# Order of the feed-forward norm's PE transposes, with the hand-off of hF to PE in two halves

A Trainium2 kernel in raw Bass, reviewed for correctness before it was run.

## The reference

~~~python
import math
import jax, jax.numpy as jnp
from jax import lax
import numpy as np
D_MODEL = 1024
BATCH = 1
SEQ = 512
DEPTH = 2
MEM_LEN = 256
RMS_EPS = 1e-6
POOL_GROUPS = 4
POOL_GROUP_W = D_MODEL // 16
POOL_W = POOL_GROUPS * POOL_GROUP_W
POOL_WINDOWS = (2, 4, 8, 16)
MOBA_HEADS = 4
MOBA_HD = D_MODEL // 16
MOBA_W = MOBA_HEADS * MOBA_HD
MOBA_BLOCK = 256
MOBA_TOPK = 3
MOBA_Q_CHUNK = 16
ROPE_THETA = 500000.0
ROPE_DIMS = MOBA_HD // 4
DN_HEADS = 8
DN_HD = D_MODEL // 16
DN_W = DN_HEADS * DN_HD
DN_CONV = 4
DN_CHUNK = 64
N_BRANCH = 3
OFF_POOL = 0
OFF_MOBA = OFF_POOL + POOL_W
OFF_DN_QKV = OFF_MOBA + 3 * MOBA_W
OFF_DN_BETA = OFF_DN_QKV + 3 * DN_W
OFF_DN_ALPHA = OFF_DN_BETA + DN_HEADS
OFF_DN_Z = OFF_DN_ALPHA + DN_HEADS
OFF_GATE = OFF_DN_Z + DN_W
IN_COLS = OFF_GATE + N_BRANCH * D_MODEL
XA_HEADS = 4
XA_HD = D_MODEL // 8
XA_W = XA_HEADS * XA_HD
DENSE_FF = 2816
N_EXPERTS = 8
MOE_TOPK = 2
EXPERT_FF = DENSE_FF // 2
N_DENSE = (DEPTH + 1) // 2
N_MOE = DEPTH // 2
kernel_name = "hybrid_pool_moba_gdn_moe_block"
def rmsnorm(x, g):
    x32 = x.astype(jnp.float32)
    y = x32 * lax.rsqrt(jnp.mean(x32 * x32, axis=-1, keepdims=True) + RMS_EPS)
    return (y * g.astype(jnp.float32)).astype(x.dtype)
def l2norm(x):
    x32 = x.astype(jnp.float32)
    return x32 * lax.rsqrt(jnp.sum(x32 * x32, axis=-1, keepdims=True) + RMS_EPS)
def partial_rope(x, positions):
    half = ROPE_DIMS // 2
    inv_freq = jnp.power(ROPE_THETA, -jnp.arange(half, dtype=jnp.float32) * 2.0 / ROPE_DIMS)
    ang = positions.astype(jnp.float32)[:, :, None] * inv_freq
    cos = jnp.cos(ang)[:, :, None, :].astype(x.dtype)
    sin = jnp.sin(ang)[:, :, None, :].astype(x.dtype)
    x1 = x[..., :half]
    x2 = x[..., half:ROPE_DIMS]
    return jnp.concatenate([x1 * cos - x2 * sin, x2 * cos + x1 * sin, x[..., ROPE_DIMS:]], axis=-1)
def pool_mixer(p, pool_w, pool_scale):
    B, S, _ = p.shape
    pg = p.reshape(B, S, POOL_GROUPS, POOL_GROUP_W).astype(jnp.float32)
    cs = jnp.cumsum(pg, axis=1)
    t1 = jnp.arange(1, S + 1, dtype=jnp.float32)
    outs = []
    for gi, w in enumerate(POOL_WINDOWS):
        c = cs[:, :, gi]
        lagged = jnp.pad(c, ((0, 0), (w, 0), (0, 0)))[:, :S]
        count = jnp.minimum(t1, float(w))[None, :, None]
        outs.append((c - lagged) / count - pg[:, :, gi])
    pooled = jnp.stack(outs, axis=2).astype(p.dtype)
    mixed = jnp.einsum('bsgc,gcd->bsgd', pooled, pool_w)
    return mixed.reshape(B, S, POOL_W) * pool_scale
def moba_attention(q, k, v):
    B, S, H, hd = q.shape
    nb = -(-S // MOBA_BLOCK)
    s_pad = nb * MOBA_BLOCK
    topk = min(MOBA_TOPK, nb)
    pad = ((0, 0), (0, 0), (0, s_pad - S), (0, 0))
    qh = jnp.pad(q.transpose(0, 2, 1, 3), pad)
    kb = jnp.pad(k.transpose(0, 2, 1, 3), pad).reshape(B, H, nb, MOBA_BLOCK, hd)
    vb = jnp.pad(v.transpose(0, 2, 1, 3), pad).reshape(B, H, nb, MOBA_BLOCK, hd)
    kbar = jnp.mean(kb.astype(jnp.float32), axis=3)
    scale = hd ** -0.5
    bi = jnp.arange(B)[:, None, None, None]
    hi = jnp.arange(H)[None, :, None, None]
    blk_ids = jnp.arange(nb)
    def chunk(ci):
        start = ci * MOBA_Q_CHUNK
        c = start // MOBA_BLOCK
        qc = lax.dynamic_slice_in_dim(qh, start, MOBA_Q_CHUNK, axis=2)
        gate = jnp.einsum('bhqd,bhnd->bhqn', qc.astype(jnp.float32), kbar)
        gate = jnp.where(blk_ids < c, gate, -jnp.inf)
        _, idx = lax.top_k(gate, topk)
        valid = idx < c
        kg = kb[bi, hi, idx]
        vg = vb[bi, hi, idx]
        s_sel = jnp.einsum('bhqd,bhqknd->bhqkn', qc, kg).astype(jnp.float32) * scale
        s_sel = jnp.where(valid[..., None], s_sel, -jnp.inf)
        s_sel = s_sel.reshape(B, H, MOBA_Q_CHUNK, topk * MOBA_BLOCK)
        k_own = lax.dynamic_index_in_dim(kb, c, axis=2, keepdims=False)
        v_own = lax.dynamic_index_in_dim(vb, c, axis=2, keepdims=False)
        s_own = jnp.einsum('bhqd,bhnd->bhqn', qc, k_own).astype(jnp.float32) * scale
        qpos = start + jnp.arange(MOBA_Q_CHUNK)
        kpos = c * MOBA_BLOCK + jnp.arange(MOBA_BLOCK)
        s_own = jnp.where(kpos[None, :] <= qpos[:, None], s_own, -jnp.inf)
        p = jax.nn.softmax(jnp.concatenate([s_sel, s_own], axis=-1), axis=-1).astype(q.dtype)
        p_sel = p[..., :topk * MOBA_BLOCK].reshape(B, H, MOBA_Q_CHUNK, topk, MOBA_BLOCK)
        p_own = p[..., topk * MOBA_BLOCK:]
        return (jnp.einsum('bhqkn,bhqknd->bhqd', p_sel, vg)
                + jnp.einsum('bhqn,bhnd->bhqd', p_own, v_own))
    out = lax.map(chunk, jnp.arange(s_pad // MOBA_Q_CHUNK))
    out = out.transpose(1, 0, 3, 2, 4).reshape(B, s_pad, H, hd)[:, :S]
    return out.reshape(B, S, H * hd)
def short_conv(x, w):
    S = x.shape[1]
    K = w.shape[0]
    xp = jnp.pad(x, ((0, 0), (K - 1, 0), (0, 0)))
    y = w[0] * xp[:, :S]
    for j in range(1, K):
        y = y + w[j] * xp[:, j:j + S]
    return y
def gated_delta_rule(q, k, v, g, beta):
    B, H, S, dk = q.shape
    dv = v.shape[-1]
    C = DN_CHUNK
    nc = S // C
    def chunks(t):
        return t.reshape(t.shape[:2] + (nc, C) + t.shape[3:])
    q, k, v, g, beta = chunks(q), chunks(k), chunks(v), chunks(g), chunks(beta)
    G = jnp.cumsum(g, axis=-1)
    tril = jnp.tril(jnp.ones((C, C), dtype=bool))
    strict = jnp.tril(jnp.ones((C, C), dtype=bool), -1)
    decay = jnp.exp(jnp.where(tril, G[..., :, None] - G[..., None, :], -jnp.inf))
    kbeta = k * beta[..., None]
    a = jnp.where(strict, jnp.einsum('bhnid,bhnjd->bhnij', kbeta, k) * decay, 0.0)
    lhs = a + jnp.eye(C, dtype=jnp.float32)
    rhs = jnp.concatenate([v * beta[..., None], kbeta * jnp.exp(G)[..., None]], axis=-1)
    sol = lax.linalg.triangular_solve(lhs, rhs, left_side=True, lower=True, unit_diagonal=True)
    u = sol[..., :dv]
    w = sol[..., dv:]
    aqk = jnp.einsum('bhnid,bhnjd->bhnij', q, k) * decay
    q_dec = q * jnp.exp(G)[..., None]
    g_last = G[..., -1]
    k_dec = k * jnp.exp(g_last[..., None] - G)[..., None]
    def step(state, xs):
        u_c, w_c, qd_c, aqk_c, kd_c, gl_c = xs
        v_new = u_c - jnp.einsum('bhcd,bhde->bhce', w_c, state)
        o_c = (jnp.einsum('bhcd,bhde->bhce', qd_c, state)
               + jnp.einsum('bhij,bhje->bhie', aqk_c, v_new))
        state = state * jnp.exp(gl_c)[..., None, None] + jnp.einsum('bhcd,bhce->bhde', kd_c, v_new)
        return state, o_c
    xs = (jnp.moveaxis(u, 2, 0), jnp.moveaxis(w, 2, 0), jnp.moveaxis(q_dec, 2, 0),
          jnp.moveaxis(aqk, 2, 0), jnp.moveaxis(k_dec, 2, 0), jnp.moveaxis(g_last, 2, 0))
    _, o = lax.scan(step, jnp.zeros((B, H, dk, dv), jnp.float32), xs)
    return jnp.moveaxis(o, 0, 2).reshape(B, H, S, dv)
def deltanet_mixer(qkv, b_raw, a_raw, z, conv_w, a_log, dt_bias, norm_g):
    B, S, _ = qkv.shape
    qkv = jax.nn.silu(short_conv(qkv, conv_w))
    qkv = qkv.reshape(B, S, 3, DN_HEADS, DN_HD).transpose(2, 0, 3, 1, 4)
    q = l2norm(qkv[0]) * (DN_HD ** -0.5)
    k = l2norm(qkv[1])
    v = qkv[2].astype(jnp.float32)
    beta = jax.nn.sigmoid(b_raw.astype(jnp.float32)).transpose(0, 2, 1)
    g = -jnp.exp(a_log.astype(jnp.float32)) * jax.nn.softplus(
        a_raw.astype(jnp.float32) + dt_bias.astype(jnp.float32))
    g = g.transpose(0, 2, 1)
    o = gated_delta_rule(q, k, v, g, beta).transpose(0, 2, 1, 3)
    o = o * lax.rsqrt(jnp.mean(o * o, axis=-1, keepdims=True) + RMS_EPS) * norm_g.astype(jnp.float32)
    o = o * jax.nn.silu(z.astype(jnp.float32).reshape(B, S, DN_HEADS, DN_HD))
    return o.reshape(B, S, DN_W).astype(z.dtype)
def memory_cross_attention(h, mem_n, wq, wkv, wo):
    B, S, _ = h.shape
    M = mem_n.shape[1]
    q = (h @ wq).reshape(B, S, XA_HEADS, XA_HD)
    kv = (mem_n @ wkv).reshape(B, M, 2, XA_HEADS, XA_HD)
    s = jnp.einsum('bshd,bmhd->bhsm', q, kv[:, :, 0]).astype(jnp.float32) * (XA_HD ** -0.5)
    p = jax.nn.softmax(s, axis=-1).astype(h.dtype)
    o = jnp.einsum('bhsm,bmhd->bshd', p, kv[:, :, 1]).reshape(B, S, XA_W)
    return o @ wo
def swiglu(h, w_gate_up, w_down):
    gate, up = jnp.split(h @ w_gate_up, 2, axis=-1)
    return (jax.nn.silu(gate) * up) @ w_down
def moe_ffn(h, router, w_gate_up, w_down):
    B, S, D = h.shape
    hf = h.reshape(B * S, D)
    logits = (hf @ router).astype(jnp.float32)
    top_logit, top_idx = lax.top_k(logits, MOE_TOPK)
    top_w = jax.nn.softmax(top_logit, axis=-1)
    combine = jnp.sum(jax.nn.one_hot(top_idx, N_EXPERTS, dtype=jnp.float32) * top_w[..., None], axis=1)
    combine = combine.astype(h.dtype)
    y = jnp.zeros_like(hf)
    for e in range(N_EXPERTS):
        y = y + combine[:, e:e + 1] * swiglu(hf, w_gate_up[e], w_down[e])
    return y.reshape(B, S, D)
def setup_inputs(seed: int = 0) -> dict:
    f32 = jnp.float32
    ks = iter(jax.random.split(jax.random.key(seed), 40))
    def nrm(shape, scale):
        return jax.random.normal(next(ks), shape, f32) * scale
    def gain(shape):
        return 1.0 + nrm(shape, 0.02)
    x = nrm((BATCH, SEQ, D_MODEL), 1.0)
    mem = nrm((BATCH, MEM_LEN, D_MODEL), 1.0)
    positions = jnp.broadcast_to(jnp.arange(SEQ, dtype=jnp.int32)[None, :], (BATCH, SEQ))
    mix_norm_g = gain((DEPTH, D_MODEL))
    w_in = nrm((DEPTH, D_MODEL, IN_COLS), D_MODEL ** -0.5)
    pool_w = nrm((DEPTH, POOL_GROUPS, POOL_GROUP_W, POOL_GROUP_W), POOL_GROUP_W ** -0.5)
    pool_scale = 1.0 + nrm((DEPTH, POOL_W), 0.1)
    dn_conv_w = nrm((DEPTH, DN_CONV, 3 * DN_W), DN_CONV ** -0.5)
    dn_a_log = jnp.log(jax.random.uniform(next(ks), (DEPTH, DN_HEADS), f32, 1.0, 16.0))
    dt = jnp.exp(jax.random.uniform(next(ks), (DEPTH, DN_HEADS), f32, math.log(1e-3), math.log(1e-1)))
    dn_dt_bias = dt + jnp.log(-jnp.expm1(-dt))
    dn_norm_g = gain((DEPTH, DN_HD))
    w_up_pool = nrm((DEPTH, POOL_W, D_MODEL), POOL_W ** -0.5)
    w_up_moba = nrm((DEPTH, MOBA_W, D_MODEL), MOBA_W ** -0.5)
    w_up_dn = nrm((DEPTH, DN_W, D_MODEL), DN_W ** -0.5)
    w_out = nrm((DEPTH, D_MODEL, D_MODEL), D_MODEL ** -0.5)
    xa_norm_g = gain((DEPTH, D_MODEL))
    mem_norm_g = gain((DEPTH, D_MODEL))
    xa_wq = nrm((DEPTH, D_MODEL, XA_W), D_MODEL ** -0.5)
    xa_wkv = nrm((DEPTH, D_MODEL, 2 * XA_W), D_MODEL ** -0.5)
    xa_wo = nrm((DEPTH, XA_W, D_MODEL), XA_W ** -0.5)
    ffn_norm_g = gain((DEPTH, D_MODEL))
    dense_w_gate_up = nrm((N_DENSE, D_MODEL, 2 * DENSE_FF), D_MODEL ** -0.5)
    dense_w_down = nrm((N_DENSE, DENSE_FF, D_MODEL), DENSE_FF ** -0.5)
    moe_router = nrm((N_MOE, D_MODEL, N_EXPERTS), D_MODEL ** -0.5)
    moe_w_gate_up = nrm((N_MOE, N_EXPERTS, D_MODEL, 2 * EXPERT_FF), D_MODEL ** -0.5)
    moe_w_down = nrm((N_MOE, N_EXPERTS, EXPERT_FF, D_MODEL), EXPERT_FF ** -0.5)
    final_norm_g = gain((D_MODEL,))
    return {"x": x, "mem": mem, "positions": positions, "mix_norm_g": mix_norm_g, "w_in": w_in,
            "pool_w": pool_w, "pool_scale": pool_scale, "dn_conv_w": dn_conv_w, "dn_a_log": dn_a_log,
            "dn_dt_bias": dn_dt_bias, "dn_norm_g": dn_norm_g, "w_up_pool": w_up_pool,
            "w_up_moba": w_up_moba, "w_up_dn": w_up_dn, "w_out": w_out, "xa_norm_g": xa_norm_g,
            "mem_norm_g": mem_norm_g, "xa_wq": xa_wq, "xa_wkv": xa_wkv, "xa_wo": xa_wo,
            "ffn_norm_g": ffn_norm_g, "dense_w_gate_up": dense_w_gate_up, "dense_w_down": dense_w_down,
            "moe_router": moe_router, "moe_w_gate_up": moe_w_gate_up, "moe_w_down": moe_w_down,
            "final_norm_g": final_norm_g}
def reference(x, mem, positions, mix_norm_g, w_in, pool_w, pool_scale, dn_conv_w, dn_a_log,
              dn_dt_bias, dn_norm_g, w_up_pool, w_up_moba, w_up_dn, w_out, xa_norm_g, mem_norm_g,
              xa_wq, xa_wkv, xa_wo, ffn_norm_g, dense_w_gate_up, dense_w_down, moe_router,
              moe_w_gate_up, moe_w_down, final_norm_g):
    B, S, D = x.shape
    for layer in range(DEPTH):
        h = rmsnorm(x, mix_norm_g[layer])
        proj = h @ w_in[layer]
        p_in = proj[..., OFF_POOL:OFF_MOBA]
        mqkv = proj[..., OFF_MOBA:OFF_DN_QKV].reshape(B, S, 3, MOBA_HEADS, MOBA_HD)
        mq = partial_rope(mqkv[:, :, 0], positions)
        mk = partial_rope(mqkv[:, :, 1], positions)
        mv = mqkv[:, :, 2]
        dn_qkv = proj[..., OFF_DN_QKV:OFF_DN_BETA]
        dn_b = proj[..., OFF_DN_BETA:OFF_DN_ALPHA]
        dn_a = proj[..., OFF_DN_ALPHA:OFF_DN_Z]
        dn_z = proj[..., OFF_DN_Z:OFF_GATE]
        gates = jax.nn.sigmoid(proj[..., OFF_GATE:].astype(jnp.float32)).astype(x.dtype)
        gates = gates.reshape(B, S, N_BRANCH, D)
        y_pool = pool_mixer(p_in, pool_w[layer], pool_scale[layer]) @ w_up_pool[layer]
        y_moba = moba_attention(mq, mk, mv) @ w_up_moba[layer]
        y_dn = deltanet_mixer(dn_qkv, dn_b, dn_a, dn_z, dn_conv_w[layer], dn_a_log[layer],
                              dn_dt_bias[layer], dn_norm_g[layer]) @ w_up_dn[layer]
        merged = gates[:, :, 0] * y_pool + gates[:, :, 1] * y_moba + gates[:, :, 2] * y_dn
        x = x + merged @ w_out[layer]
        x = x + memory_cross_attention(rmsnorm(x, xa_norm_g[layer]), rmsnorm(mem, mem_norm_g[layer]),
                                       xa_wq[layer], xa_wkv[layer], xa_wo[layer])
        h = rmsnorm(x, ffn_norm_g[layer])
        if layer % 2 == 0:
            x = x + swiglu(h, dense_w_gate_up[layer // 2], dense_w_down[layer // 2])
        else:
            x = x + moe_ffn(h, moe_router[layer // 2], moe_w_gate_up[layer // 2], moe_w_down[layer // 2])
    return rmsnorm(x, final_norm_g)
_drawn_inputs = setup_inputs
def setup_inputs(seed=0):
    import zlib
    import numpy as np
    out = dict(_drawn_inputs(seed))
    spreads = {}
    factors = {'xa_norm_g': 7.218, 'mem_norm_g': 8.0, 'final_norm_g': 7.874, 'ffn_norm_g': 4.437}
    for name, (base, spread) in spreads.items():
        noise = np.random.default_rng([zlib.crc32(name.encode()), seed]).standard_normal(out[name].shape)
        drawn = base * np.exp(spread * noise) if base else spread * noise
        out[name] = __import__('jax').numpy.asarray(drawn.astype(out[name].dtype))
    for name, factor in factors.items():
        out[name] = (out[name] * factor).astype(out[name].dtype)
    return out
~~~

## The kernel before

This version passed the check below.

Parts that the change does not touch are left out, as marked.

~~~python
from contextlib import ExitStack
import numpy as np
import concourse.bass as bass
from concourse import mybir
F32 = mybir.dt.float32
F32R = mybir.dt.float32r
I32 = mybir.dt.int32
ALU = mybir.AluOpType
ACT = mybir.ActivationFunctionType
AX = mybir.AxisListType
P = 128
SEQ = 512
D = 1024
DEPTH = 2
MEM = 256
KT = D // P
TT = SEQ // P
RMS_EPS = 1e-6
POOL_WINDOWS = (2, 4, 8, 16)
HD = 64
PAIRS = 4
CH = 64
NC = SEQ // CH
MOBA_PAIRS = 2
XH = 4
FF = 1408
FT = FF // P
NE = 8
DENSE_PARTS = 2
CAP = 256
PASSES = SEQ // CAP
NQ = NE * PASSES
ST = CAP // P
UNIT = KT * P
PART_UNITS = 3 * FT + 1
HALF = UNIT // 2
MIX_UNITS = 2 + 2 + MOBA_PAIRS * 2 + PAIRS * 4 + KT * 4 + KT + 4 + XH * 2 + KT // 2
LEVELS = 6
ROPE_HALF = 8
ROPE_THETA = 500000.0
NEG = -1e30
MAGIC = 12582912.0
V_MIXG, V_XAG, V_MEMG, V_FFNG, V_FING = 0, 8, 16, 24, 32
V_CONV = 40
V_POOLS = 88
V_DNG = 90
V_ALOG = 91
V_DTB = 95
V_ROUTED = 99
V_PART = 100
V_NPART = V_PART + NE
NV = V_NPART + 1
C_ID, C_ONE, C_BONE, C_ROT, C_UB, C_VB = 0, 128, 256, 384, 512, 640
C_V64, C_U64, C_LOW, C_UPI, C_ID64, C_LV1 = 768, 832, 896, 960, 1024, 1088
C_LVT = 1152
C_CAUS = C_LVT + LEVELS * 64
C_CNT = C_CAUS + SEQ
C_FREQ = C_CNT + 2 * SEQ
C_RANK = C_FREQ + 1
C_EPS = C_RANK + NE
C_SU = C_EPS + 1
C_SLOT = C_SU + P
C_JPASS = C_SLOT + CAP
C_JPART = C_JPASS + NQ
C_JNUM = C_JPART + NQ
C_JLT = C_JNUM + NQ + 1
NCST = C_JLT + NQ * NQ
# ... lines 68 to 112 left out
def program(nc, x_t, mem_t, pos, cst, vec, wsm, wst, out_t):
    ctx = ExitStack()
    with ctx:
        def sb(name, shape, dt=F32):
            return ctx.enter_context(nc.sbuf_tensor(name, shape, dt))
        def sem(name):
            return ctx.enter_context(nc.semaphore(name))
        X = sb("X", [P, KT, SEQ])
        h_hi = sb("h_hi", [P, KT, SEQ], F32R)
        h_lo = sb("h_lo", [P, KT, SEQ], F32R)
        C = sb("C", [P, NCST])
        vecs = sb("vecs", [P, NV])
        NSM = 2 * P + KT * 16 + KT * NE
# ... lines 126 to 140 left out
        AR_COLS = 12900
        with ExitStack() as same:
            def first(name, shape, dt):
                return same.enter_context(nc.sbuf_tensor(name, shape, dt))
# ... lines 145 to 148 left out
        with ExitStack() as same:
# ... lines 150 to 152 left out
            PT = first("PT", [P, ST, SEQ], F32R)
        AR = sb("AR", [P, AR_COLS])
# ... lines 155 to 165 left out
        ps = ctx.enter_context(nc.psum_tensor("ps", [P, 8, SEQ], F32))
# ... lines 167 to 177 left out
        STEPS = [(h, t) for h in range(2) for t in range(TT)]
# ... lines 179 to 285 left out
        hg, hh = B_lo, B_hi
        def raw_of(s, turn, c=slice(0, UNIT)):
            return raw[:, bass.ds(turn * 2 + s, 1), c].rearrange("p a n -> p (a n)")
        GB = (6, 7, 2, 3, 4, 5, 6, 7)
        SB = (6, 7, 0, 1, 2, 3, 4, 5)
# ... lines 291 to 343 left out
        def _(pool):
            def rest(s, turn):
                pool.wait_ge(hi_full[s], 1).then_inc(hi_full[s], -1)
                nc.gpsimd.tensor_tensor(w_lo[:, s, :], raw_of(s, turn), w_hi[:, s, :].bitcast(F32),
                                        ALU.subtract).then_inc(pool_own, 1)
                pool.wait_ge(pool_own, 1).then_inc(pool_own, -1)
                pool.sem_inc(raw_free[s], 1)
# ... lines 351 to 353 left out
            with pool.Fori(0, DEPTH):
# ... lines 355 to 360 left out
                with pool.Fori(0, n_jobs) as j:
                    pool.wait_ge(dve_pool, 1).then_inc(dve_pool, -1)
                    pool.sem_inc(pool_dve, 1)
                    with pool.Fori(0, FT) as i:
                        turn = pool.snap((j + i + 1) % 2, min_val=0, max_val=1)
                        for half in range(2):
                            pool.wait_ge(high_full[1], 1).then_inc(high_full[1], -1)
                            c = slice(half * HALF, (half + 1) * HALF)
                            nc.gpsimd.tensor_tensor(w_lo[:, 1, c], raw_of(1, turn, c), w_hi[:, 1, c].bitcast(F32),
                                                    ALU.subtract).then_inc(pool_own, 1)
                            pool.wait_ge(pool_own, 1).then_inc(pool_own, -1)
                            pool.sem_inc(split_full[1] if half else first_full[1], 1)
# ... lines 373 to 375 left out
                        nc.gpsimd.tensor_tensor(t[:, CAP:2 * CAP], hid, t[:, 0:CAP].bitcast(F32),
                                                ALU.subtract).then_inc(pool_own, 1)
                        pool.wait_ge(pool_own, 1).then_inc(pool_own, -1)
                        pool.sem_inc(pool_dve, 1)
        @block.tensor
        def _(pe):
# ... lines 382 to 406 left out
            def gather(alone=False):
                for f in range(KT):
# ... lines 409 to 412 left out
                    for h, part in enumerate((H_hi, H_lo)):
                        for t in range(TT):
                            last = mm(ps[:, GB[f], h * CAP:(h + 1) * CAP], part[:, t, f * P:(f + 1) * P], Pm[:, t, :],
                                      start=(t == 0), stop=(t == TT - 1))
                    last.then_inc(to_act if alone or f % 2 == 0 else to_dve, 1)
                for _ in range(2):
                    pe.wait_ge(act_pe, 1).then_inc(act_pe, -1)
# ... lines 420 to 452 left out
            with pe.Fori(0, DEPTH) as lay:
# ... lines 454 to 523 left out
                with pe.Fori(0, PAIRS // 2):
# ... lines 525 to 531 left out
                    for g in range(2):
                        for u in range(2 if g == 0 else 0, 4):
                            unit(u % 2, h_hi, h_lo).then_inc(to_dve if u < 3 else to_act, 1)
                    for g in range(2):
                        for u in range(2):
# ... lines 537 to 583 left out
                    for n in range(NC):
                        for g in range(2):
                            b = 2 + 3 * g
                            if n == 0:
                                pe.wait_ge(act_pe, 1).then_inc(act_pe, -1)
                            else:
                                pe.wait_ge(dve_pe, 1).then_inc(dve_pe, -1)
                            both(lambda q: ps[q, b, 0:CH], lambda q: wT[g][q, n, :], lambda q: St[g][q, :], CH).then_inc(to_dve, 1)
# ... lines 592 to 635 left out
                def head(more):
                    pe.wait_ge(dve_pe, 1).then_inc(dve_pe, -1)
                    for t in range(-1, TT):
                        if t + 1 < TT:
                            mm(ps[:, 3 + 3 * ((t + 1) % 2), 0:MEM], xq[:, (t + 1) * P:(t + 2) * P], xk,
                               start=True, stop=True).then_inc(to_dve, 1)
                        if more and t == 0:
                            unit(0, h_hi, h_lo).then_inc(split_free[0], 1)
                        if more and t == 1:
                            unit(1, N_hi, N_lo, MEM).then_inc(split_free[1], 1)
                        if t >= 0:
                            if t >= 2:
                                pe.wait_ge(act_pe, 1).then_inc(act_pe, -1)
                            pe.wait_ge(dve_pe, 1).then_inc(dve_pe, -1)
                            for k in range(2):
                                last = nc.tensor.transpose(ps[:, 4 + 3 * (t % 2), k * P:(k + 1) * P],
                                                           xp[:, t % 2, k * P:(k + 1) * P], ident)
                            last.then_inc(to_act, 1)
                    for _ in range(2):
                        pe.wait_ge(act_pe, 1).then_inc(act_pe, -1)
                    for k in range(2):
                        last = mm(ps[:, 5, :], xvh[:, k, :], xpT[:, k, :], start=(k == 0), stop=(k == 1))
                    last.then_inc(to_dve, 1)
                    pe.wait_ge(dve_pe, 1).then_inc(dve_pe, -1)
                with pe.Fori(0, XH - 1):
                    head(True)
                head(False)
                with pe.Fori(0, KT // 4):
                    for s in range(2):
                        pe.wait_ge(split_full[s], 1).then_inc(split_full[s], -1)
                        pe.wait_ge(acc_free[s], 1).then_inc(acc_free[s], -1)
                        for j in range(2):
                            for k in range(4):
                                c = (j * 4 + k) * P
                                last = prod3(ps[:, (s, 2 + s)[j], :], w_hi[:, s, c:c + P], w_lo[:, s, c:c + P],
                                             B_hi[:, k, :], B_lo[:, k, :], k == 0, k == 3)
                        last.then_inc(to_dve, 1)
                sumsq()
                pe.wait_ge(dve_pe, 1).then_inc(dve_pe, -1)
                for i in range(2 * TT):
                    t, b = i // 2, 2 + i % 2
                    if i >= 2:
                        pe.wait_ge(dve_pe, 1).then_inc(dve_pe, -1)
                    for a in range(4):
                        last = nc.tensor.transpose(ps[:, b, a * P:(a + 1) * P],
                                                   hF[:, (i % 2) * 4 + a, t * P:(t + 1) * P], ident)
                    last.then_inc(to_act, 1)
                for t in range(TT):
                    for k in range(KT):
                        c = 2 * P + KT * 16 + k * NE
                        last = mm(ps[:, 4 + t, 0:NE], hF[:, k, t * P:(t + 1) * P], wsmall[:, c:c + NE],
                                  start=(k == 0), stop=(k == KT - 1))
                last.then_inc(to_dve, 1)
                for _ in range(3):
                    pe.wait_ge(dve_pe, 1).then_inc(dve_pe, -1)
                for t in range(TT):
                    for u in range(t + 1):
                        mm(ps[:, 4, t * NE:(t + 1) * NE], C[:, C_SU:C_SU + P] if u == t else C[:, C_ONE:C_ONE + P],
                           mask[:, u, :], start=(u == 0), stop=(u == t))
                for u in range(TT):
                    last = mm(ps[:, 4, TT * NE:(TT + 1) * NE], C[:, C_ONE:C_ONE + P], mask[:, u, :],
                              start=(u == 0), stop=(u == TT - 1))
                last.then_inc(to_dve, 1)
                for s in range(2):
                    pe.wait_ge(split_full[s], 1).then_inc(split_full[s], -1)
                    pe.sem_inc(first_full[s], 1)
                    pe.sem_inc(split_full[s], 1)
                pe.wait_ge(dve_pe, 1).then_inc(dve_pe, -1)
                gather(alone=True)
                for _ in range(2):
                    pe.wait_ge(act_pe, 1).then_inc(act_pe, -1)
                slots()
                pe.wait_ge(dve_pe, 1).then_inc(dve_pe, -1)
                n_jobs = pe.value_load(jobs[0:1, NQ + 1:NQ + 2], min_val=1, max_val=NQ)
                with pe.Fori(0, n_jobs):
                    with pe.Fori(0, FT):
                        narrow(0).then_inc(to_act, 1)
                        narrow(1).then_inc(to_dve, 1)
                    pe.wait_ge(dve_pe, 1).then_inc(dve_pe, -1)
                    gather()
                    pe.wait_ge(hidden_ready, 1).then_inc(hidden_ready, -1)
                    for f in range(FT):
                        s = f % 2
                        for half in range(2):
                            pe.wait_ge(split_full[s] if half else first_full[s], 1).then_inc(split_full[s] if half else first_full[s], -1)
                            for st in range(ST):
                                c = slice(half * HALF, (half + 1) * HALF)
                                last = prod3(ps[:, 2 + 2 * st + half, :], hh[:, f, st * P:(st + 1) * P],
                                             hh[:, f, CAP + st * P:CAP + (st + 1) * P], w_hi[:, s, c], w_lo[:, s, c],
                                             f == 0, f == FT - 1)
                                if f == FT - 1:
                                    last.then_inc(to_act, 1)
                            if f < FT - 1:
                                last.then_inc(split_free[s] if half else half_free[s], 1)
                    pe.wait_ge(first_full[1], 1).then_inc(first_full[1], -1)
                    pe.wait_ge(split_full[1], 1).then_inc(split_full[1], -1)
# ... lines 732 to 753 left out
        def _(act):
# ... lines 755 to 762 left out
            def norm_high(k):
                act.wait_ge(dve_act, 1).then_inc(dve_act, -1)
                fn(h_hi[:, k, :], (tB, tC)[k % 2][:, :], ACT.Copy, act_dve)
            def norm(src, n=SEQ, b=2):
                act.preload_act_table_set("natural_log_exp_and_others")
# ... lines 768 to 771 left out
                for _ in range(2):
                    act.wait_ge(to_act, 1).then_inc(to_act, -1)
                rsqrt(rinv[:, 0:n], ps[:, b, 0:n], 1.0 / D, act_dve)
            def high(s, turn):
                act.wait_ge(raw_full[s], 1).then_inc(raw_full[s], -1)
                act.wait_ge(split_free[s], 1).then_inc(split_free[s], -1)
                nc.scalar.activation(w_hi[:, s, :], raw_of(s, turn), ACT.Copy).then_inc(hi_full[s], 1)
            def high1(s, turn):
                act.wait_ge(raw_full[s], 1).then_inc(raw_full[s], -1)
                act.wait_ge(half_free[s], 1).then_inc(half_free[s], -1)
                nc.scalar.activation(w_hi[:, s, 0:HALF], raw_of(s, turn, slice(0, HALF)), ACT.Copy).then_inc(high_full[s], 1)
            def high2(s, turn):
                act.wait_ge(split_free[s], 1).then_inc(split_free[s], -1)
                nc.scalar.activation(w_hi[:, s, HALF:UNIT], raw_of(s, turn, slice(HALF, UNIT)), ACT.Copy) \
                    .then_inc(high_full[s], 1)
            def gathered(step):
                for f in range(0, KT, step):
                    act.wait_ge(to_act, 1).then_inc(to_act, -1)
                    fn(hg[:, f, :], ps[:, GB[f], :], ACT.Copy, act_pe)
            def slots():
                for st in range(ST):
                    act.wait_ge(to_act, 1).then_inc(to_act, -1)
                    fn(PT[:, st, :], ps[:, 6 + st, :], ACT.Copy, act_pe)
            for s in range(2):
                act.sem_inc(split_free[s], 1)
# ... lines 797 to 804 left out
            with act.Fori(0, DEPTH) as lay:
# ... lines 806 to 817 left out
                for pair in range(MOBA_PAIRS):
                    for i in range(len(STEPS) + 1):
# ... lines 820 to 826 left out
                        if i > 0:
                            b, nk = (i - 1) % 2, STEPS[i - 1][1] + 1
                            act.wait_ge(to_act, 1).then_inc(to_act, -1)
                            fn(pT[:, b, 0:nk, :].rearrange("p a b -> p (a b)"), ps[:, 4 + 3 * b, 0:nk * P], ACT.Copy, act_pe)
                act.wait_ge(to_act, 1).then_inc(to_act, -1)
                fn(baT[0:16, :], ps[0:16, 2, :], ACT.Copy, act_pe)
                act.wait_ge(dve_act, 1).then_inc(dve_act, -1)
                fn(spl[:, 0], spl[:, 0], ACT.Exp)
# ... lines 835 to 841 left out
                with act.Fori(0, PAIRS // 2):
# ... lines 843 to 850 left out
                    for g in range(2):
                        for u in range(3):
# ... lines 853 to 855 left out
                            y = (Qt[g], Kt[g], Vv[g])[u]
                            fn(y, (tB, tC, tD)[u][:, :], ACT.Silu, *((conv_read,) if g == 0 else ()), *((act_pe,) if u == 2 else ()))
                            if u < 2:
                                fn(sqs[g][u], y, ACT.Square, act_pe)
# ... lines 860 to 868 left out
                    for l in range(1, LEVELS):
                        for g in range(2):
                            act.wait_ge(to_act, 1).then_inc(to_act, -1)
                            fn(flat(P1[g]), ps[:, 2 + 3 * g, :], ACT.Copy, act_pe)
                    for g in range(2):
                        act.wait_ge(to_act, 1).then_inc(to_act, -1)
                        fn(flat(Uu[g]), ps[:, 2 + 3 * g, :], ACT.Copy)
                        fn(flat(wT[g]), ps[:, 3 + 3 * g, :], ACT.Copy, act_pe)
                    for g in range(2):
                        act.wait_ge(dve_act, 1).then_inc(dve_act, -1)
# ... lines 879 to 896 left out
                act.wait_ge(dve_act, 1).then_inc(dve_act, -1)
                norm(X)
                for u in range(4):
                    norm_high(2 * u)
                    act.wait_ge(to_act, 1).then_inc(to_act, -1)
                    act.sem_inc(split_free[u % 2], 1)
                    norm_high(2 * u + 1)
                    if u == 3:
                        fn(xv, ps[:, 4:6, :], ACT.Copy, act_pe)
                    high(u % 2, 1 - u // 2)
                for s in range(2):
                    high(s, 1)
                def head(turn):
                    for t in range(TT + 1):
                        if t < TT:
                            b = t % 2
                            act.wait_ge(dve_act, 1).then_inc(dve_act, -1)
                            fn(xp[:, b], ps[:, 3 + 3 * b, 0:MEM], ACT.Exp, act_dve, bias=xst[:, b, 0:1],
                               scale=float(P) ** -0.5, accum_out=xst[:, b, 1:2])
                        if turn is not None and t in (1, 2):
                            high(t - 1, turn)
                        if t > 0:
                            b = (t - 1) % 2
                            act.wait_ge(to_act, 1).then_inc(to_act, -1)
                            fn(xpT[:, :, (t - 1) * P:t * P], ps[:, 4 + 3 * b, 0:MEM].rearrange("p (a b) -> p a b", a=2),
                               ACT.Copy, act_pe)
                with act.Fori(0, XH - 1) as h:
                    head(h % 2)
                head(None)
                with act.Fori(0, KT // 4) as i:
                    for s in range(2):
                        high(s, (i + 1) % 2)
                act.wait_ge(dve_act, 1).then_inc(dve_act, -1)
                norm(X)
                for i in range(2 * TT):
                    act.wait_ge(to_act, 1).then_inc(to_act, -1)
                    fn(H_hi[:, i // 2, (i % 2) * SEQ:(i % 2 + 1) * SEQ], ps[:, 2 + i % 2, :], ACT.Copy, act_dve)
                act.wait_ge(dve_act, 1).then_inc(dve_act, -1)
                fn(m3, m3, ACT.Exp, act_dve)
                act.preload_act_table(ACT.Silu)
                gathered(1)
                slots()
                act.wait_ge(dve_act, 1).then_inc(dve_act, -1)
                n_jobs = act.value_load(jobs[0:1, NQ + 1:NQ + 2], min_val=1, max_val=NQ)
                with act.Fori(0, n_jobs) as j:
                    with act.Fori(0, FT) as i:
                        turn = act.snap((j + i + 1) % 2, min_val=0, max_val=1)
                        high1(0, turn)
                        act.wait_ge(to_act, 1).then_inc(to_act, -1)
                        act.sem_inc(split_free[0], 1)
                        fn(gu, ps[:, 0, 0:CAP], ACT.Silu, acc_free[0], act_dve)
                        high2(0, turn)
                        high1(1, turn)
                        high2(1, turn)
                        act.wait_ge(dve_act, 1).then_inc(dve_act, -1)
                        fn(hh[:, bass.ds(i, 1), 0:CAP].rearrange("p a n -> p (a n)"), hid, ACT.Copy, act_pool)
                    gathered(2)
                    with act.Fori(0, FT // 2) as i:
                        turn = act.snap((j + i) % 2, min_val=0, max_val=1)
                        for s in range(2):
                            high1(s, turn)
                            high2(s, turn)
                    for half in range(2):
                        for st in range(ST):
                            act.wait_ge(to_act, 1).then_inc(to_act, -1)
                            if st == ST - 1:
                                act.sem_inc(split_free[0] if half else half_free[0], 1)
                            fn(Y_hi[:, st, half * SEQ:(half + 1) * SEQ], ps[:, 2 + 2 * st + half, :], ACT.Copy,
                               act_dve, scale=ws[:, st:st + 1])
                    for s in range(2):
                        high1(s, (j + 1) % 2)
                        high2(s, (j + 1) % 2)
                    slots()
# ... lines 970 to 972 left out
        def _(dve):
            V = nc.vector
# ... lines 975 to 979 left out
            def parts(src, hi, lo, *posts):
                v(V.tensor_copy(hi, src))
                v(V.tensor_tensor(lo, src, hi.bitcast(F32), ALU.subtract), *posts)
            def tile_of(t, i):
                return t[:, bass.ds(i, 1), :].rearrange("p a n -> p (a n)")
            def norm(g):
                dve.wait_ge(act_dve, 1).then_inc(act_dve, -1)
                def scaled(k):
                    V.scalar_tensor_tensor(out=(tB, tC)[k % 2][:, :], in0=X[:, k, :], scalar=vecs[:, g + k:g + k + 1],
                                           in1=rinv[:, :], op0=ALU.mult, op1=ALU.mult).then_inc(dve_act, 1)
                scaled(0)
                scaled(1)
                for k in range(KT):
                    dve.wait_ge(act_dve, 1).then_inc(act_dve, -1)
                    v(V.tensor_tensor(h_lo[:, k, :], (tB, tC)[k % 2][:, :], h_hi[:, k, :].bitcast(F32), ALU.subtract), dve_pe)
                    if k + 2 < KT:
                        scaled(k + 2)
# ... lines 997 to 1007 left out
            v(V.tensor_scalar(tC[:, :], tB[:, :], float(1 / (2 * np.pi)), MAGIC, ALU.mult, ALU.add))
            v(V.tensor_scalar(tC[:, :], tC[:, :], MAGIC, None, ALU.subtract))
            c1 = 6.28125
            c2 = float(np.float32(np.round((2 * np.pi - c1) * 2 ** 22) / 2 ** 22))
# ... lines 1012 to 1019 left out
            with dve.Fori(0, DEPTH) as lay:
                dve.wait_ge(load_vec, 16).then_inc(load_vec, -16)
                norm(V_MIXG)
                for b in range(2):
# ... lines 1024 to 1027 left out
                    v(V.tensor_copy(px[b][:, 16:], ps[:, b, :]), acc_free[b])
                def shifted(o, i, sh, rows=slice(0, P)):
                    v(V.tensor_tensor(o[rows, :], i[rows, 16:], i[rows, 16 - sh:16 + SEQ - sh], ALU.add))
                lo_half, hi_half = slice(0, HD), slice(HD, P)
                for b, out in ((0, tB), (1, tC)):
                    shifted(pw[0][:, 16:], px[b], 1)
# ... lines 1034 to 1038 left out
                    v(V.tensor_tensor(out[:, :], out[:, :], C[:, C_CNT + b * SEQ:C_CNT + (b + 1) * SEQ], ALU.mult))
                    v(V.tensor_tensor(out[:, :], out[:, :], px[b][:, 16:], ALU.subtract), dve_pe)
                for b in range(2):
                    dve.wait_ge(to_dve, 1).then_inc(to_dve, -1)
# ... lines 1043 to 1090 left out
                with dve.Fori(0, PAIRS // 2) as j:
# ... lines 1092 to 1134 left out
                    for g in range(2):
                        dve.wait_ge(to_dve, 1).then_inc(to_dve, -1)
                        v(V.tensor_copy(AT[g], bank(2 + 3 * g)))
                        v(V.tensor_tensor(XX[g], A_[g], rows(C_LV1, CH), ALU.mult))
                        v(V.tensor_tensor(XX[g], rows(C_ID64, CH), XX[g], ALU.subtract))
                        v(V.tensor_tensor(MT[g], AT[g], rows(C_LVT + CH, CH), ALU.mult), dve_pe)
                    for g in range(2):
                        v(V.tensor_tensor(XT[g], AT[g], rows(C_LVT, CH), ALU.mult))
                        v(V.tensor_tensor(XT[g], rows(C_ID64, CH), XT[g], ALU.subtract), dve_pe)
                    for l in range(1, LEVELS):
                        for g in range(2):
                            if l < LEVELS - 1:
                                dve.wait_ge(to_dve, 1).then_inc(to_dve, -1)
                                v(V.tensor_tensor(XX[g], XX[g], bank(3 + 3 * g), ALU.subtract))
                                v(V.tensor_tensor(MT[g], AT[g], rows(C_LVT + (l + 1) * CH, CH), ALU.mult))
                            dve.wait_ge(to_dve, 1).then_inc(to_dve, -1)
                            v(V.tensor_tensor(XT[g], XT[g], bank(4 + 3 * g), ALU.subtract), dve_pe)
                    for n in range(NC):
                        for g in range(2):
                            dve.wait_ge(to_dve, 1).then_inc(to_dve, -1)
                            v(V.tensor_tensor(vn[g], Uu[g][:, n, :], ps[:, 2 + 3 * g, 0:CH], ALU.subtract), dve_pe)
                            dve.wait_ge(to_dve, 1).then_inc(to_dve, -1)
                            v(V.tensor_scalar(oo[g][:, n, :], ps[:, 3 + 3 * g, 0:CH], tk[g][:, 3, n:n + 1], None, ALU.mult))
# ... lines 1158 to 1188 left out
                with dve.Fori(0, KT // 2) as i:
                    for s in range(2):
# ... lines 1191 to 1194 left out
                        v(V.scalar_tensor_tensor(out=tD[:, 0:MEM], in0=tile_of(memx, i * 2 + s), scalar=gmem[:, bass.ds(i * 2 + s, 1)],
                                                 in1=rinv[:, 0:MEM], op0=ALU.mult, op1=ALU.mult))
                        parts(tD[:, 0:MEM], tile_of(N_hi, i * 2 + s), tile_of(N_lo, i * 2 + s))
                dve.sem_inc(dve_act, 1)
                norm(V_XAG)
                for s in range(2):
                    dve.wait_ge(to_dve, 1).then_inc(to_dve, -1)
                    dve.sem_inc(split_free[s], 1)
                with dve.Fori(0, XH) as h:
                    v(V.tensor_copy(xq, ps[:, 0, :]), acc_free[0])
                    v(V.tensor_copy(xk, ps[:, 1, 0:MEM]), acc_free[1])
                    v(V.tensor_copy(xvh, xv[:, :, bass.ds(h * P, P)]), dve_pe)
                    for t in range(TT + 1):
                        if t < TT:
                            b = t % 2
                            dve.wait_ge(to_dve, 1).then_inc(to_dve, -1)
                            v(V.tensor_reduce(xst[:, b, 0:1], ps[:, 3 + 3 * b, 0:MEM], AX.X, ALU.max))
                            v(V.tensor_scalar(xst[:, b, 0:1], xst[:, b, 0:1], -float(P) ** -0.5, None, ALU.mult), dve_act)
                        if t > 0:
                            b = (t - 1) % 2
                            dve.wait_ge(act_dve, 1).then_inc(act_dve, -1)
                            v(V.reciprocal(xst[:, b, 2:3], xst[:, b, 1:2]))
                            v(V.tensor_scalar(xp[:, b], xp[:, b], xst[:, b, 2:3], None, ALU.mult), dve_pe)
                    dve.wait_ge(to_dve, 1).then_inc(to_dve, -1)
                    parts(ps[:, 5, :], tile_of(B_hi, h), tile_of(B_lo, h), dve_pe)
                with dve.Fori(0, KT // 4) as i:
                    for s in range(2):
                        dve.wait_ge(to_dve, 1).then_inc(to_dve, -1)
                        dve.sem_inc(split_free[s], 1)
                        for jj in range(2):
                            x = tile_of(X, i * 4 + 2 * s + jj)
                            v(V.tensor_tensor(x, x, ps[:, (s, 2 + s)[jj], :], ALU.add), *((acc_free[s],) if jj else ()))
                dve.sem_inc(dve_act, 1)
                dve.wait_ge(act_dve, 1).then_inc(act_dve, -1)
                for k in range(KT):
                    v(V.scalar_tensor_tensor(out=hF[:, k, :], in0=X[:, k, :], scalar=vecs[:, V_FFNG + k:V_FFNG + k + 1],
                                             in1=rinv[:, :], op0=ALU.mult, op1=ALU.mult))
                dve.sem_inc(dve_pe, 1)
                for i in range(2 * TT):
                    dve.wait_ge(act_dve, 1).then_inc(act_dve, -1)
                    c = slice((i % 2) * SEQ, (i % 2 + 1) * SEQ)
                    v(V.tensor_tensor(H_lo[:, i // 2, c], ps[:, 2 + i % 2, :], H_hi[:, i // 2, c].bitcast(F32), ALU.subtract),
                      dve_pe)
                dve.wait_ge(to_dve, 1).then_inc(to_dve, -1)
                v(V.tensor_copy(lg, ps[:, 4:8, 0:NE]))
                rank = C[:, None, C_RANK:C_RANK + NE].to_broadcast([P, TT, NE])
                def spread(m):
                    return m[:, :, None].to_broadcast([P, TT, NE])
                def best(m, oh):
                    v(V.tensor_reduce(m, lg, AX.X, ALU.max))
                    v(V.tensor_tensor(tt1, lg, spread(m), ALU.is_ge))
                    v(V.tensor_tensor(tt1, tt1, rank, ALU.mult))
                    v(V.tensor_reduce(m3, tt1, AX.X, ALU.max))
                    v(V.tensor_tensor(oh, tt1, spread(m3), ALU.is_ge))
                best(m1, oh1)
                v(V.scalar_tensor_tensor(out=lg, in0=oh1, scalar=NEG, in1=lg, op0=ALU.mult, op1=ALU.add))
                best(m2, oh2)
                v(V.tensor_tensor(m3, m2, m1, ALU.subtract), dve_act)
                dve.wait_ge(act_dve, 1).then_inc(act_dve, -1)
                v(V.tensor_scalar(m1, m3, 1.0, None, ALU.add))
                v(V.reciprocal(m1, m1))
                v(V.tensor_tensor(m2, m3, m1, ALU.mult))
                v(V.tensor_tensor(mask, oh1, oh2, ALU.add))
                v(V.tensor_tensor(oh1, oh1, spread(m1), ALU.mult))
                v(V.tensor_tensor(oh2, oh2, spread(m2), ALU.mult))
                v(V.tensor_tensor(comb[:, :, 0:NE], oh1, oh2, ALU.add))
                every = vecs[:, None, V_PART:V_PART + NE].to_broadcast([P, TT, NE])
                for m in (comb[:, :, 0:NE], mask):
                    v(V.scalar_tensor_tensor(out=m, in0=m, scalar=vecs[:, V_ROUTED:V_ROUTED + 1], in1=every,
                                             op0=ALU.mult, op1=ALU.add), *((dve_pe,) if m is mask else ()))
                dve.wait_ge(to_dve, 1).then_inc(to_dve, -1)
                v(V.scalar_tensor_tensor(out=rk[:, :, 0:NE], in0=ps[:, 4, 0:TT * NE].rearrange("p (a b) -> p a b", a=TT), scalar=1.0,
                                         in1=mask, op0=ALU.add, op1=ALU.mult))
                v(V.tensor_scalar(rk[:, :, 0:NE], rk[:, :, 0:NE], 1.0, None, ALU.subtract))
                v(V.memset(rk[:, :, NE:NE + 1], -1.0))
                v(V.memset(comb[:, :, NE:NE + 1], 0.0))
                v(V.tensor_copy(cnt, ps[:, 4, TT * NE:(TT + 1) * NE]))
                v(V.tensor_copy(rj, rk[:, :, 0]))
# ... lines 1273 to 1292 left out
                v(V.tensor_copy(jobs[:, NQ + 1:NQ + 2], jn), dve_sp, dve_pe, dve_act, dve_pool)
                def halves(half):
                    return slice(half * HALF, (half + 1) * HALF)
                def rest(s, half, turn):
                    c = halves(half)
                    dve.wait_ge(high_full[s], 1).then_inc(high_full[s], -1)
                    v(V.tensor_tensor(w_lo[:, s, c], raw_of(s, turn, c), w_hi[:, s, c].bitcast(F32), ALU.subtract),
                      *((split_full[s], raw_free[s]) if half else (first_full[s],)))
                def place(e, j):
                    v(V.tensor_scalar(rj, rk[:, :, bass.ds(e, 1)].rearrange("p a b -> p (a b)"), jbase[:, bass.ds(j, 1)],
                                      None, ALU.subtract))
                    v(V.tensor_copy(cj, comb[:, :, bass.ds(e, 1)].rearrange("p a b -> p (a b)")))
                    for t in range(TT):
# ... lines 1306 to 1316 left out
                with dve.Fori(0, n_jobs) as j:
# ... lines 1318 to 1332 left out
                    with dve.Fori(0, FT // 2) as i:
                        turn = dve.snap((j + i) % 2, min_val=0, max_val=1)
                        for s in range(2):
                            for half in range(2):
                                rest(s, half, turn)
                    for half in range(2):
                        for st in range(ST):
                            c = slice(half * SEQ, (half + 1) * SEQ)
                            dve.wait_ge(act_dve, 1).then_inc(act_dve, -1)
                            v(V.scalar_tensor_tensor(out=Y_lo[:, st, c], in0=ps[:, 2 + 2 * st + half, :],
                                                     scalar=ws[:, st:st + 1], in1=Y_hi[:, st, c].bitcast(F32),
                                                     op0=ALU.mult, op1=ALU.subtract), dve_pe)
                    for half in range(2):
                        rest(0, half, (j + 1) % 2)
                    for f in range(KT):
                        dve.wait_ge(to_dve, 1).then_inc(to_dve, -1)
                        v(V.tensor_tensor(X[:, f, :], X[:, f, :], ps[:, SB[f], :], ALU.add),
                          *((acc_free[SB[f]],) if SB[f] < 2 else (dve_pe,) if f in (1, KT - 1) else ()))
                    for half in range(2):
                        rest(1, half, (j + 1) % 2)
# ... lines 1353 to 1396 left out
def kernel(**inputs):
# ... lines 1398 to 1437 left out
    args = [nc.dram_tensor(k, v.shape, mybir.dt.from_np(v.dtype), kind="ExternalInput").ap() for k, v in arrays.items()]
    out = nc.dram_tensor("out_t", (P, KT, SEQ), F32, kind="ExternalOutput").ap()
# ... lines 1440 to 1444 left out
~~~

## The change

The transposes that turn the normalised activations `hF` into the token-major `H_hi`/`H_lo` pair are reordered. All four token tiles of feature tiles 0–3 come first, then those of feature tiles 4–7. VectorE now announces `hF` in two halves, after k=3 and after k=7, so TensorE and ScalarE can begin on the first half while VectorE is still scaling the second. The PSUM ping-pong over banks 2 and 3 and the hi/lo split keep their form.

~~~diff
--- before.py
+++ after.py
@@ -670,16 +670,17 @@
                                 last = prod3(ps[:, (s, 2 + s)[j], :], w_hi[:, s, c:c + P], w_lo[:, s, c:c + P],
                                              B_hi[:, k, :], B_lo[:, k, :], k == 0, k == 3)
                         last.then_inc(to_dve, 1)
                 sumsq()
-                pe.wait_ge(dve_pe, 1).then_inc(dve_pe, -1)
                 for i in range(2 * TT):
-                    t, b = i // 2, 2 + i % 2
+                    half, t, b = i // TT, i % TT, 2 + i % 2
+                    if t == 0:
+                        pe.wait_ge(dve_pe, 1).then_inc(dve_pe, -1)
                     if i >= 2:
                         pe.wait_ge(dve_pe, 1).then_inc(dve_pe, -1)
                     for a in range(4):
                         last = nc.tensor.transpose(ps[:, b, a * P:(a + 1) * P],
-                                                   hF[:, (i % 2) * 4 + a, t * P:(t + 1) * P], ident)
+                                                   hF[:, half * 4 + a, t * P:(t + 1) * P], ident)
                     last.then_inc(to_act, 1)
                 for t in range(TT):
                     for k in range(KT):
                         c = 2 * P + KT * 16 + k * NE
@@ -929,9 +930,9 @@
                 act.wait_ge(dve_act, 1).then_inc(dve_act, -1)
                 norm(X)
                 for i in range(2 * TT):
                     act.wait_ge(to_act, 1).then_inc(to_act, -1)
-                    fn(H_hi[:, i // 2, (i % 2) * SEQ:(i % 2 + 1) * SEQ], ps[:, 2 + i % 2, :], ACT.Copy, act_dve)
+                    fn(H_hi[:, i % TT, (i // TT) * SEQ:(i // TT + 1) * SEQ], ps[:, 2 + i % 2, :], ACT.Copy, act_dve)
                 act.wait_ge(dve_act, 1).then_inc(dve_act, -1)
                 fn(m3, m3, ACT.Exp, act_dve)
                 act.preload_act_table(ACT.Silu)
                 gathered(1)
@@ -1227,14 +1228,13 @@
                 dve.sem_inc(dve_act, 1)
                 dve.wait_ge(act_dve, 1).then_inc(act_dve, -1)
                 for k in range(KT):
                     v(V.scalar_tensor_tensor(out=hF[:, k, :], in0=X[:, k, :], scalar=vecs[:, V_FFNG + k:V_FFNG + k + 1],
-                                             in1=rinv[:, :], op0=ALU.mult, op1=ALU.mult))
-                dve.sem_inc(dve_pe, 1)
+                                             in1=rinv[:, :], op0=ALU.mult, op1=ALU.mult), *((dve_pe,) if k % 4 == 3 else ()))
                 for i in range(2 * TT):
                     dve.wait_ge(act_dve, 1).then_inc(act_dve, -1)
-                    c = slice((i % 2) * SEQ, (i % 2 + 1) * SEQ)
-                    v(V.tensor_tensor(H_lo[:, i // 2, c], ps[:, 2 + i % 2, :], H_hi[:, i // 2, c].bitcast(F32), ALU.subtract),
+                    c = slice((i // TT) * SEQ, (i // TT + 1) * SEQ)
+                    v(V.tensor_tensor(H_lo[:, i % TT, c], ps[:, 2 + i % 2, :], H_hi[:, i % TT, c].bitcast(F32), ALU.subtract),
                       dve_pe)
                 dve.wait_ge(to_dve, 1).then_inc(to_dve, -1)
                 v(V.tensor_copy(lg, ps[:, 4:8, 0:NE]))
                 rank = C[:, None, C_RANK:C_RANK + NE].to_broadcast([P, TT, NE])
~~~

## The check

The check is the build for the chip, then a run in the instruction-level simulator with its race detector on. The run must end, and the outputs must be finite and agree with the reference within bounds. The ways it can end:

A. it passes
B. a data race: two accesses to the same memory (SBUF, PSUM or DRAM) that nothing orders, a PSUM bank conflict among them
C. a semaphore race: a wait that different increments can meet, or an increment or clear that is not ordered with a wait and can change what the wait sees
D. deadlock or hang: instructions wait on each other for ever, whether the build finds the cycle, the simulator stops, or the run times out
E. NaN or inf turns up in an output or on the way
F. wrong values: finite, but they differ from the reference by more than the check allows
G. a read of memory that was never written or still holds another tile's data, or an access out of bounds
H. the build refuses the kernel: no space, an operand or instruction that the hardware rules do not allow, or a check of the builder such as low-precision accumulation
I. the chip stops the program with an error

## The review, before the run

**Indices.** With TT=4, `half, t, b = i // TT, i % TT, 2 + i % 2`. PE transposes `hF[:, half * 4 + a, t * P:(t + 1) * P]` into columns a·128 of bank b. ACT stores to `H_hi[:, i % TT, (i // TT) * SEQ:...]`, and DVE uses the same slice for `H_lo`. Tile t and features half·512..+511 agree on all three engines, and all eight blocks are covered once. Safe.

**hF readiness.** Trips 0–3 read only k=0..3, which the increment at k=3 covers. Trips 4–7 need k=7. The logits matmuls come later still. Safe.

**Bank 2 before trip 0.** ACT's `rsqrt` reads `ps[:, b, 0:n]` with b=2. DVE waits for its `act_dve` before k=0, so PE's first write is ordered after that read. Safe.

**Totals on `dve_pe`.** DVE posts 2 (k=3, k=7), 8 (`H_lo`) and 1 (mask), which is 11. PE takes 1 (i=0), 1+1 (i=2, 3), 2 (i=4), 1+1+1 (i=5..7) and then 3 before the rank matmuls, which is also 11. Nothing is left over. No cycle appears either: i=4 needs the fifth increment (`H_lo` 2), which depends only on PE trip 2. The `to_act` and `act_dve` counts stay at 8 each.

**Which increment meets which wait.** The total balances, but the order has to be checked, because one counting semaphore now carries two meanings. DVE issues the whole k loop before any `H_lo` subtract, so the posts come in this order:
1. k=3
2. k=7
3. `H_lo` 0
4. `H_lo` 1
5. `H_lo` 2, and so on

PE consumes them as follows:
- i=0 takes #1 (k=3), correct.
- i=2 takes #2, which is k=7. It needs `H_lo` 0 (#3), because it overwrites bank 2.
- i=3 takes #3, which is `H_lo` 0. It needs `H_lo` 1 (#4), because it overwrites bank 3.
- i=4 takes #4 and #5, ending at `H_lo` 2, correct for bank 2.
- i=5, 6, 7 take #6, #7, #8, which are `H_lo` 3, 4, 5, correct.

The second-half token is posted before the first bank-free token, yet PE waits for it only at i=4. Trips 2 and 3 therefore run one token early. In the old code a single hF token was consumed at the start, so trip 2 really met `H_lo` 0.

**Consequence.** At trip 2, PE's `nc.tensor.transpose(ps[:, b, ...])` writes bank 2 with only k=7 behind it. ACT's `fn(H_hi[...], ps[:, 2 + i % 2, :], ...)` for trip 0 has no path to k=7. DVE's `V.tensor_tensor(H_lo[...], ps[:, 2 + i % 2, :], ...)` for trip 0 comes after k=7 in DVE's program order. Neither read is ordered against the write.

The timing makes an overlap likely. k=4..7 is four 512-element fp32 VectorE ops, while PE and ACT need only two short trips. ACT's copy is probably done by then, and k=7 releases PE's write and DVE's read of bank 2 almost together. The Trainium skill's PSUM page says a TensorE write and a VectorE read of one bank and quadrant at the same time is a collision error. Trip 3 has the same fault on bank 3 against `H_lo` 1.

**Values.** If the run continued, `H_lo` 0 could be token tile 2 minus tile 0's high part, and `H_lo` 1 could be spoiled the same way. The race is reported before any comparison.

**Semaphore race.** All `dve_pe` posts here come from DVE in program order. Several could already be pending in the version that passed, so this is a wrong token and not an unordered increment.

**Least trusted place:** `if i >= 2: pe.wait_ge(dve_pe, 1)` at i=2 and i=3.

A 3%, B 90%, C 3%, D 1%, E 0%, F 2%, G 0%, H 0%, I 1%

Forecast: B

## The result

The version failed with a data race.

~~~text
PsumBankConflict: PSUM bank conflict (core 0): PE WRITE(ps) and the earlier Activation READ(ps) both use PSUM bank 2, partitions 0-31, and nothing orders them: the earlier instruction is Activation instruction #324 and engine PE is only synchronized with Activation instructions through #323. Two engines may not access one 2048-byte PSUM bank within the same 32-partition quadrant at the same time, reads included and whether or not their bytes overlap (here partitions 0-127 on Activation and 0-127 on PE): the bank is one single-ported RAM per partition and the hardware does not arbitrate. On trn2 the NEFF runs to completion and NRT reports TRAINIUM_NC_ERROR_TYPE_PSUM_COLLISION (NRT_EXEC_COMPLETED_WITH_ERR, code 1004), a colliding read can return corrupted data and a colliding Activation or DVE write is mostly dropped; measured for every pairing of a PE write, an Activation read or write and a DVE read or write in one block, clean across quadrants and across banks. Order the two with a semaphore wait, or put them on different banks. (neuron-cc's scheduler fences such pairs, in a pass concourse does not run; Tile serializes the accesses to each PSUM bank.)
Prior Instruction I-3969 : ACT Activation out=[dt.float32r@h_hi_set:[[4096, 128], [1, 512]]] in=[dt.float32@ps_set+1024:[[4096, 128], [1, 512]], 0, 1, 0] func=ActivationFunctionType.Copy  update:S[act_own]++1
Current Instruction I-2567 :  PE Matmult out=[dt.float32@ps_set+1024:[[4096, 128], [1, 128]]] in=[dt.float32@C_set:[[3771, 128], [1, 128]], dt.float32@AR_set+6400:[[12900, 128], [1, 128]]] start_tensor_calc=True stop_tensor_calc=True is_transpose=True tile_size=(128, 128) tile_position=(0, 0) 
~~~

## The repair

A later version passed the same check. Against the failing version:

~~~diff
--- before.py
+++ after.py
@@ -667,19 +667,19 @@
                         for j in range(2):
                             for k in range(4):
                                 c = (j * 4 + k) * P
                                 last = prod3(ps[:, (s, 2 + s)[j], :], w_hi[:, s, c:c + P], w_lo[:, s, c:c + P],
                                              B_hi[:, k, :], B_lo[:, k, :], k == 0, k == 3)
                         last.then_inc(to_dve, 1)
                 sumsq()
                 for i in range(2 * TT):
                     half, t, b = i // TT, i % TT, 2 + i % 2
-                    if t == 0:
+                    if i in (0, 2):
                         pe.wait_ge(dve_pe, 1).then_inc(dve_pe, -1)
                     if i >= 2:
                         pe.wait_ge(dve_pe, 1).then_inc(dve_pe, -1)
                     for a in range(4):
                         last = nc.tensor.transpose(ps[:, b, a * P:(a + 1) * P],
                                                    hF[:, half * 4 + a, t * P:(t + 1) * P], ident)
                     last.then_inc(to_act, 1)
                 for t in range(TT):
                     for k in range(KT):
~~~

## Why

The fault is in what the `dve_pe` increments mean, not in how many there are. PE waits on one counting semaphore for two kinds of news: a half of `hF` is ready, or bank 2 or 3 has been read. A wait for 1 takes whichever increment comes next.

VectorE runs the whole `for k in range(KT)` loop before the `H_lo` loop. With `*((dve_pe,) if k % 4 == 3 else ())` its posts are, in order: k=3, k=7, `H_lo` 0, `H_lo` 1, `H_lo` 2 and so on.

PE in the failing version consumes them like this:
- Trip 0 (`if t == 0`) takes k=3.
- Trip 1 takes none.
- Trip 2 (`if i >= 2`) takes k=7, where it needed `H_lo` 0.
- Trip 3 takes `H_lo` 0, where it needed `H_lo` 1.
- Trip 4 takes two, `H_lo` 1 and `H_lo` 2, and is back in step.

So trip 2 overwrites bank 2 knowing only that VectorE has finished scaling. Before k=0 VectorE waited for ScalarE's `rsqrt`, so k=7 orders PE after that, but not after ScalarE's copy of trip 0. This fits "only synchronized with Activation instructions through #323" against a copy that is #324.

The operands agree. `ps_set+1024` is bank 2, at 512 fp32 per bank. `H_hi` spans TT·1024 = 4096 columns, exactly the 4096-column row of `h_hi_set`, so the copy's output at offset 0 is `H_hi[:, 0, 0:512]`, trip 0. PE's next write to bank 2 is trip 2. Trip 4 cannot be the one reported, since by then PE holds `H_lo` 2. The source `AR_set+6400` does not fix the trip alone, because the start of `hF` is not printed.

VectorE's trip-0 subtract also reads bank 2 after k=7 and is just as unordered. Trip 3 has the matching fault on bank 3 against VectorE's `H_lo` 1 read. For ScalarE's trip-1 copy, `H_lo` 0 gives no order either: it follows only the trip-0 copy. The run stopped at one report, so these other pairs rest on the code.

The repair changes one condition, `if t == 0:` to `if i in (0, 2):`. Trip 2 now takes k=7 and `H_lo` 0. Trips 3 to 7 take `H_lo` 1 to 5, one each. `H_lo` n comes after VectorE's wait on `act_dve`, which ScalarE posts with its copy n, so one token covers both readers of the bank. Trips 4 to 7 need k=7, which is already held. PE still takes 8 in the loop and 3 after it, 11 in all, so nothing is left over.

This cures the ordering and does not merely silence the check, and the run passed. Moving the second-half wait earlier gives up little, because `H_lo` 0 follows k=7 in VectorE's order anyway. Only trips 0 and 1 can overlap the scaling in either version. The index changes on PE, ScalarE and VectorE have nothing to do with the fault and stay.

Not settled by any run shown: how far apart in time the accesses were, whether the outputs would have been wrong, and whether a separate semaphore for the halves would also pass (not run).

## On a chip

It could do real harm: the page "PSUM — Partial Sum Buffer" of the Trainium skill and the tool message both say that a PE write and another engine's read in the same bank and quadrant at once collide, with status 1004 and possibly corrupted reads. By the code, even without a collision in the same cycle, VectorE could subtract trip 0's high part from trip 2's transposed data and store a wrong `H_lo`. How often the accesses would overlap in time on a chip is not shown.

## The review in hindsight

The review was right, in letter and in cause. The deciding step came after "The total balances, but the order has to be checked": it numbered the posts in VectorE's program order and matched each with a PE wait, which gave "i=2 takes #2, which is k=7".

One emphasis differed. The review judged that "ACT's copy is probably done by then" and dwelt on VectorE's read of bank 2, while the tool reported ScalarE's copy. Its text had already said that neither read is ordered against the write, so this did not affect the forecast. The detector's message speaks of synchronisation, so a guess about likely timing does not take a pair off the list.

For trip 3 the review named only `H_lo` 1. ScalarE's trip-1 copy of bank 3 is unordered there as well.

## What to carry to other kernels

When a change splits one hand-off into several on a counting semaphore that also returns buffers, list the increments in the producer's program order and name the one that each wait actually takes; equal totals do not show which increment a wait takes. If a new token is posted on the same semaphore ahead of the buffer-free tokens, check that the consumer takes it no later than at its first buffer-free wait, in addition to the token which that wait needs. For a PSUM bank in rotation, check that the token taken covers every engine that read the bank.
